# A change to a kernel

A Trainium2 kernel in raw Bass. Each change is traced through the code before it is run; then its result is given, and at the end why.

## The inputs

From the reference program:

~~~python
D_MODEL = 1024
BATCH = 1
SEQ = 2048
DEPTH = 1
DEC_BATCH = 8
DEC_SEQ = 4
PAST_LEN = 4096
PAGE_SIZE = 128
HEAD_DIM = 64
W_ATTN = D_MODEL // 2
N_HEADS_A = W_ATTN // HEAD_DIM
W_RG = D_MODEL - W_ATTN
N_RG_BLOCKS = 8
RG_BLOCK = W_RG // N_RG_BLOCKS
CONV_WIDTH = 4
RG_C = 8.0
Q_BLOCK = 128
N_GROUPS = 4
EXPERTS_PER_GROUP = 8
N_EXPERTS = N_GROUPS * EXPERTS_PER_GROUP
TOP_K = 2
D_EXPERT = D_MODEL // 2
EXPERT_BLOCK = 128
RMS_EPS = 1e-6
D_IN = 3 * W_ATTN + 2 * W_RG
SB_BIAS_NEAR = -2.0
SB_BIAS_FAR = -9.0
kernel_name = 'hymba_stickbreak_rglru_hmoe_step'
~~~

The reference program's inputs, by name, type and shape:

~~~text
x_prompt: float32 [1, 2048, 1024]
x_sample: float32 [8, 4, 1024]
cache_k: float32 [1, 320, 128, 8, 64]
cache_v: float32 [1, 320, 128, 8, 64]
state_conv: float32 [1, 8, 3, 512]
state_h: float32 [1, 8, 512]
page_table: int32 [8, 32]
c_prompt: float32 [1, 1024]
c_sample: float32 [8, 1024]
w_ada: float32 [1, 1024, 6144]
b_ada: float32 [1, 6144]
norm_mix: float32 [1, 1024]
norm_ffn: float32 [1, 1024]
w_in: float32 [1, 1024, 2560]
sb_bias: float32 [1, 8]
norm_attn: float32 [1, 8, 64]
conv_w: float32 [1, 4, 512]
conv_b: float32 [1, 512]
rg_wa: float32 [1, 8, 64, 64]
rg_ba: float32 [1, 512]
rg_wx: float32 [1, 8, 64, 64]
rg_bx: float32 [1, 512]
rg_lambda: float32 [1, 512]
norm_rg: float32 [1, 512]
w_out: float32 [1, 1024, 1024]
w_group: float32 [1, 1024, 4]
b_group: float32 [1, 4]
w_router: float32 [1, 1024, 32]
b_router: float32 [1, 32]
w1: float32 [1, 32, 1024, 512]
w3: float32 [1, 32, 1024, 512]
w2: float32 [1, 32, 512, 1024]
final_norm: float32 [1024]
~~~

## The kernel

This version passes the check below. Parts that the changes do not touch are left out, as marked.

~~~python
import math
from contextlib import ExitStack
import numpy as np
import concourse.bass as bass
from concourse import mybir
F32 = mybir.dt.float32
BF16 = mybir.dt.bfloat16
I32 = mybir.dt.int32
U32 = mybir.dt.uint32
ALU = mybir.AluOpType
ACT = mybir.ActivationFunctionType
AX_X = mybir.AxisListType.X
P = 128
# ... lines 14 to 16 left out
BS, TS = 8, 4
NS = BS * TS
NTOK = SEQ + NS
PAST, PAGE = 4096, 128
NPAGES = PAST // PAGE
NPHYS = 320
H, DH = 8, 64
WA = H * DH
WR = D - WA
FC = WR // P
CONV = 4
RGC = 8.0
NG, EPG = 4, 8
NE = NG * EPG
# ... lines 31 to 33 left out
STRIPS = 4
Q = P // STRIPS
UNITS = G // Q
# ... lines 37 to 43 left out
GRP = 512
NGRP = SEQ // GRP
TPG = GRP // P
NT = SEQ // P
# ... lines 48 to 52 left out
for _name, _rows in (("b_ada", 16), ("norm_mix", KC), ("conv_w", CONV * FC), ("conv_b", FC), ("rg_ba", FC),
                     ("rg_bx", FC), ("rg_lambda", FC), ("norm_rg", FC), ("norm_attn", FC)):
    VEC_ROWS[_name] = (_n, _rows)
# ... lines 56 to 61 stand in the diff
class Kit:
    def __init__(self, nc, stack, clears=True):
        self.nc, self.stack, self.sems = nc, stack, []
        if clears:
            stack.callback(self.clear)
    def sb(self, name, shape, dt=F32):
        return self.stack.enter_context(self.nc.sbuf_tensor(name, shape, dt))
    def ps(self, name, shape, dt=F32):
        return self.stack.enter_context(self.nc.psum_tensor(name, shape, dt))
    def sem(self, name):
        self.sems.append(self.nc.alloc_semaphore(name=name))
        return self.sems[-1]
# ... lines 74 to 82 left out
def modulation_phase(nc, io, keep, sems):
    with ExitStack() as stack:
# ... lines 85 to 106 left out
        ident, ones, cT = keep["ident"], keep["ones"], keep["cT"]
# ... lines 108 to 111 left out
        with nc.Block() as block:
            @block.sync
            def _(sp):
# ... lines 115 to 124 left out
            def _(pool):
# ... lines 126 to 141 left out
            def _(act):
                for name, (row, rows) in VEC_ROWS.items():
                    src = io[name][0]
                    if name in ("conv_w", "norm_attn"):
                        src = src.rearrange("j n -> (j n)")
# ... lines 147 to 173 left out
            def _(pe):
# ... lines 175 to 202 left out
            def _(dve):
# ... lines 204 to 269 left out
NJ = len(JOBS)
def emptied(n, engine):
    return sum(e == engine for _, e in JOBS[:n + 1])
def projection_phase(nc, io, keep, sems):
    with ExitStack() as stack:
        k = Kit(nc, stack)
        x_t, ssq, rstd = keep["x_t"], keep["ssq"], keep["rstd"]
        xnT, xr, xc, ra, ig, yb = (keep[n] for n in ("xnT", "xr", "xc", "ra", "ig", "yb"))
# ... lines 278 to 286 left out
        bank = [k.ps(f"bank{i}", [P, 512]) for i in range(8)]
# ... lines 288 to 290 left out
            k.sem(f"p2_{n}") for n in ("xc", "ga", "th", "m2", "m", "sig", "gp", "gy", "rg", "rq", "rt", "sum", "rgn"))
        st_q, st_v, st_k, st_kT, st_rg, s_stored = (
            k.sem(f"p2_st_{n}") for n in ("q", "v", "k", "kT", "rg", "all"))
        ident, ones, vecT, modT, w_in = (keep[n] for n in ("ident", "ones", "vecT", "modT", "w_in"))
# ... lines 295 to 309 left out
        rows = lambda name: io[name][0, 0].rearrange("(g j p) h d -> g p j (h d)", j=TPG, p=P)
        cols = lambda ap: ap.rearrange("(f p) (g t) -> g p f t", p=P, t=GRP)
        qT_d, kT_d, rgT_d = cols(io["qT_d"]), cols(io["kT_d"]), cols(io["rgT_d"])
        v_d, k_d = rows("v_prompt"), rows("k_prompt")
        with nc.Block() as block:
            @block.sync
            def _(sp):
# ... lines 317 to 354 left out
            def _(pe):
                for g in range(NGRP):
                    def free_bank(name):
                        n = g * NJ + JOB[name]
                        if n >= 8:
                            of, m = divmod(n - 8, NJ)
# ... lines 361 to 364 left out
                    for c in range(KC):
                        ps = free_bank(f"xT{c}")
# ... lines 367 to 369 left out
                    def product(name, parts):
                        ps = free_bank(name)
# ... lines 372 to 376 left out
                    for part in ("xr", "yb", "q"):
                        pe.wait_ge(sems[f"w_{part}"], 16)
                        for f in range(FC):
                            of = wcol[part] + f * P
# ... lines 381 to 385 left out
                    for part in ("v", "k"):
                        pe.wait_ge(sems[f"w_{part}"], 16)
                        of = wcol[part]
# ... lines 389 to 400 left out
            def _(act):
# ... lines 402 to 454 left out
            def _(dve):
# ... lines 456 to 525 left out
            def _(pool):
# ... lines 527 to 535 left out
def sample_projection_phase(nc, io, keep, sems):
    with ExitStack() as stack:
        k = Kit(nc, stack)
        xnT = keep["xnT_s"]
        proj = k.sb("proj_s", [P, 512])
        ext = k.sb("ext_s", [P, FC, BS, CONV - 1 + TS])
        xc, ra, ig, yb, gt, th, hs = (k.sb(f"{n}_s", [P, FC, NS]) for n in ("xc", "ra", "ig", "yb", "gt", "th", "hs"))
# ... lines 543 to 548 left out
        rrow = k.sb("rrow_s", [P, NS])
        EARLY, LOCAL = len(keep["slabs"]), 2
        slab = keep["slabs"] + [k.sb(f"slab3_{i}", [P, 4 * 512])[:, :] for i in range(LOCAL)]
# ... lines 552 to 559 stand in the diff
        ident, ones, vecT, modT, w_in, cT = (keep[n] for n in ("ident", "ones", "vecT", "modT", "w_in", "cT"))
# ... lines 561 to 568 stand in the diff
        with nc.Block() as block:
            @block.sync
            def _(sp):
                for i in range(EARLY, 2 * KC):
                    if i >= EARLY + LOCAL:
                        sp.wait_ge(s["free"], i - EARLY - LOCAL + 1)
# ... lines 575 to 588 left out
            def _(pool):
# ... lines 590 to 594 left out
                pool.wait_ge(s["row"], 2)
                pool.dma_start(io["k_sample"][0].rearrange("b t h d -> (b t) (h d)"), proj[96:96 + NS, :]).then_inc(s["ri"], 16)
                pool.dma_start(io["v_sample"][0].rearrange("b t h d -> (b t) (h d)"), v_row[:, :]).then_inc(s["ri"], 16)
# ... lines 598 to 603 stand in the diff
                for f in range(FC):
                    act.activation(ra[:, f, :], ps["g"][:, f * NS:f * NS + NS], ACT.Sigmoid, bias=vcol("rg_ba", f))
                    at = (FC + f) * NS
                    act.activation(ig[:, f, :], ps["g"][:, at:at + NS], ACT.Sigmoid, bias=vcol("rg_bx", f))
# ... lines 608 to 616 left out
                act.wait_ge(s["pv"], 1)
                act.activation(v_row[:, :], ps["pv"][0:NS, :], ACT.Copy).then_inc(s["row"], 1)
# ... lines 619 to 623 left out
            def _(pe):
# ... lines 625 to 628 left out
                mm.then_inc(s["pj"], 1)
                def modulation(group, first, last):
                    for c in range(first, last):
                        i = KC * group + c
                        pe.wait_ge(s_slab[i], 16)
                        for b in range(4):
                            mm = pe.matmul(ps[f"mod{group}"][32 * b:32 * b + 32, :], cT[:, c, :], slab[i][:, 512 * b:512 * b + 512],
                                           start=(c == 0), stop=(c == KC - 1), skip_group_check=True)
                        mm.then_inc(s["free"], 1)
                modulation(0, 0, 2)
                pe.wait_ge(s["pje"], 1)
# ... lines 640 to 645 stand in the diff
                    for f in range(FC):
                        at = (n * FC + f) * NS
                        mm = pe.matmul(ps["g"][:, at:at + NS], keep["w_gate"][:, n, f, :], xc[:, f, :], start=True, stop=True)
# ... lines 649 to 651 left out
                mm.then_inc(s["pv"], 1)
                modulation(1, 0, KC)
                pe.wait_ge(s["last"], 1)
                pe.wait_ge(s["row"], 2)
# ... lines 656 to 664 left out
            def _(dve):
# ... lines 666 to 668 left out
                dve.tensor_copy(proj[:, :], ps["pj"][:, :]).then_inc(s["pje"], 1)
                dve.wait_ge(s["pje"], 1)
                dve.nop().then_inc(s["row"], 1)
                part4 = lambda name: part(name).rearrange("p f (b t) -> p f b t", b=BS)
                dve.wait_ge(s["pT"], 1)
                dve.tensor_copy(ext[:, :, :, CONV - 1:], part4("xr"))
                dve.tensor_copy(yb[:, :, :], part("yb"))
                for tap in range(CONV):
                    dve.drain()
                    for f in range(FC):
# ... lines 679 to 682 left out
                        else:
                            dve.scalar_tensor_tensor(out=out, in0=ext[:, f, :, tap:tap + TS], scalar=w, in1=out,
                                                     op0=ALU.mult, op1=ALU.add)
                dve.drain().then_inc(s["xc"], 1)
                dve.tensor_tensor(gt[:, :, :], yb[:, :, :], yb[:, :, :], ALU.mult)
                dve.drain()
# ... lines 689 to 701 stand in the diff
                    if group == 0:
                        dve.wait_ge(s["bias"], 128)
                    dve.wait_ge(s["free"], KC * (group + 1))
                    dve.tensor_tensor(mod_rows[:, group, :], ps[f"mod{group}"][:, :], b_rows[:, group, :], ALU.add).then_inc(s["mrow"], 1)
# ... lines 706 to 731 left out
                dve.tensor_copy(conv_row[:, :], ps["pj"][0:NCONV, :]).then_inc(s["lrow"], 1)
                dve.tensor_copy(h_row[:, :], ps["pv"][0:BS + 1, :]).then_inc(s["lrow"], 1)
# ... lines 734 to 740 left out
def attention_phase(nc, io, keep, sems):
    PAIRS, TPAIRS, PPI = H // 2, NT // 2, 20
    ITEMS = [(pair, tp, c) for pair in range(PAIRS) for tp in range(TPAIRS) for c in range(tp // 2, -1, -1)]
    M = len(ITEMS)
    N = 4 * M
    PPC = 4
    CH = PPC * PAGE
# ... lines 748 to 768 stand in the diff
            EVENTS.append((("scores", unit), "act"))
    EVENT = {name: e for e, (name, _) in enumerate(EVENTS)}
    with ExitStack() as stack:
# ... lines 772 to 774 left out
        qT = [shared[:, SEQ * (2 + i):SEQ * (2 + i) + SEQ] for i in range(2)]
        vv = [k.sb(f"vv{i}", [P, NT, P]) for i in range(2)]
# ... lines 777 to 787 stand in the diff
        take_n, leave_n, left_n = k.sb("n_take", [P, TS]), k.sb("n_leave", [P, TS]), k.sb("n_left", [P, TS + 1])
        s_wT, wT_n = k.sb("s_wT", [P, PPC, P]), k.sb("n_wT", [4 * TS, P])
        wide_n, strip = k.sb("n_wide", [P, 4, TS]), k.sb("strip", [P, 4])
        v_new = k.sb("v_new", [4 * TS, WA])
# ... lines 792 to 800 left out
        ob = k.ps("ob", [P, 2, 2 * P])
        sob = k.ps("s_ob", [P, WA])
        s_set, s_z, s_lv, s_tk, s_in, s_sc, s_w, s_t, s_cd, s_ca, s_pv, s_o, s_fill = (
            k.sem(f"p4_{n}") for n in ("set", "z", "lv", "tk", "in", "sc", "w", "t", "cd", "ca", "pv", "o", "fill"))
        s_kq0, s_kq = k.sem("p4_kq_first"), [k.sem(f"p4_kq{i}") for i in range(2)]
# ... lines 806 to 812 stand in the diff
        def item(n):
            pair, tp, c = ITEMS[n // 4]
            tile, par = n % 4 // 2, n % 2
            t = 2 * tp + tile
            return pair, t, c, par, (P * (t % TPG + 1) if c == t // TPG else GRP)
        def turned(eng, *name):
            eng.wait_ge(s_t, EVENT[name] + 1)
        def copied(eng, *name):
            e = EVENT[name]
            engine = EVENTS[e][1]
# ... lines 823 to 833 stand in the diff
                def load(pair, start=0):
                    i, rows = pair % 2, slice(P * pair, P * pair + P)
                    if pair >= 2:
                        sp.wait_ge(s_z, 4 * PPI * (pair - 1))
                    sp.dma_start(qT[i][:, start:], io["qT_d"][rows, start:]).then_inc(s_kq[i], 16)
                    sp.dma_start(kT[i][:, start:], io["kT_d"][rows, start:]).then_inc(s_kq[i], 16)
                    if pair >= 2:
                        sp.wait_ge(s_pv, PPI * (pair - 1))
                    sp.dma_start(vv[i][:, :, :], io["v_prompt"][0, 0].rearrange("(t p) h d -> p t (h d)", p=P)[:, :, rows]).then_inc(s_v[i], 16)
                def zero_rows(piece):
                    for half in range(2):
# ... lines 845 to 850 stand in the diff
                    sp.dma_start(v_new[:, :], io["v_sample"][0, 4 * hb:4 * hb + 4].rearrange("b t h d -> (b t) (h d)")).then_inc(s_vn, 16)
                sp.dma_start(qT[0][:, 0:GRP], io["qT_d"][0:P, 0:GRP]).then_inc(s_kq0, 16)
                sp.dma_start(kT[0][:, 0:GRP], io["kT_d"][0:P, 0:GRP]).then_inc(s_kq0, 16)
                sp.dma_start(pages[:, :], io["page_table"].rearrange("(a b) n -> a (b n)", a=1)).then_inc(s_pg, 16)
                load(0, GRP)
                for j in range(4):
                    at = slice(32 * j, 32 * j + 32)
                    sp.dma_start(gain[at, :], io["norm_attn"][0].unsqueeze(1).to_broadcast([H, TS, DH])).then_inc(s_small, 16)
# ... lines 859 to 875 stand in the diff
                            if u == 2:
                                new_rows(1)
                            if u in (4, 8):
# ... lines 879 to 885 stand in the diff
                sp.dma_start(keep["rowsP"][:, :, :], io["mod_d"][0:1, :].to_broadcast([P, 4 * D])).then_inc(sems["rows"], 16)
                sp.wait_ge(s_spv, PPC * NU)
                sp.dma_start(keep["w_out"][:, 1, :, :], w_out_d[:, :, 512:1024]).then_inc(sems["w_out1"], 16)
                sp.wait_ge(s_fill, 48 * NE)
            @block.gpsimd
            def _(pool):
# ... lines 892 to 905 left out
                pool.affine_select(out=low[:, :], in_=low[:, :], compare_op=ALU.is_gt, fill=-1.0e30, base=0,
                                   pattern=[[-1, TS]], channel_multiplier=1)
                pool.affine_select(out=band[:, :, :], in_=band[:, :, :], compare_op=ALU.is_ge, fill=0.0, base=0,
                                   pattern=[[-32, 4], [-TS, H]], channel_multiplier=1)
                pool.drain()
# ... lines 911 to 925 stand in the diff
                    _, t, c, par, cols = item(n)
                    m = n // 4
                    turned(act, "turn", n)
                    if m >= 2:
# ... lines 930 to 940 stand in the diff
                        act.wait_ge(s_spv, PPC * u)
                    act.activation(s_wT[:, :, :], bank("w_turn", u)[:, :].rearrange("p (i q) -> p i q", i=PPC), ACT.Copy).then_inc(s_ca, 1)
                def scores(u):
                    turned(act, "scores", u)
# ... lines 945 to 948 left out
                    act.activation(s_take[:, :], z[:, :], ACT.Sigmoid, scale=SCALE, bias=bias[:, 0:1]).then_inc(s_ca, 1)
                def new_scores(hb):
# ... lines 951 to 957 left out
                    act.activation(take_n[:, :], z[:, 0:TS], ACT.Sigmoid, scale=SCALE, bias=bias[:, 0:1]).then_inc(s_ca, 1)
# ... lines 959 to 963 left out
                def outputs(m):
                    pair, tp, c = ITEMS[m]
                    if c == 0:
                        act.wait_ge(s_pv, m + 1)
                        act.activation(oT[:, pair, 2 * P * tp:2 * P * tp + 2 * P], ob[:, (pair * TPAIRS + tp) % 2, :], ACT.Copy).then_inc(s_o, 1)
# ... lines 969 to 981 stand in the diff
                        scores(u)
                    if p == 15 and u in (NY, NU):
                        normalise(u // NY - 1)
                    if n < N:
                        pair, _, _, par, cols = item(n)
                        head = 2 * pair + par
                        act.wait_ge(s_z, n + 1)
                        if n >= 4:
                            act.wait_ge(s_sc, n - 3)
                            turned(act, "turn", n - 4)
                        act.activation(leave[n % 4][:, 0:cols], zb[n % 3][:, 0:cols], ACT.Sigmoid, scale=-SCALE,
                                       bias=keep["nbiasP"][:, head:head + 1]).then_inc(s_lv, 1)
                        act.activation(take[n % 4][:, 0:cols], zb[n % 3][:, 0:cols], ACT.Sigmoid, scale=SCALE,
                                       bias=keep["biasP"][:, head:head + 1]).then_inc(s_tk, 1)
                for m in (M - 2, M - 1):
# ... lines 997 to 1028 stand in the diff
                        dve.wait_ge(s_nv, hb)
                    dve.tensor_copy(wT_n[:, :], bank("new_turn", hb)[0:4 * TS, 0:P]).then_inc(s_cd, 1)
                def new_scan(hb):
                    copied(dve, "new_scores", hb)
# ... lines 1033 to 1038 left out
                    dve.tensor_tensor(wide_n[:, :, :], strip[:, :].unsqueeze(2).to_broadcast([P, 4, TS]),
                                      take_n[:, :].unsqueeze(1).to_broadcast([P, 4, TS]), ALU.mult).then_inc(s_nw, 1)
# ... lines 1041 to 1050 left out
                def gather(hb):
                    dve.wait_ge(s_spv, PPC * NY * (hb + 1))
                    dve.tensor_tensor(o_all[:, :, :], sob[:, :].rearrange("p (h d) -> p h d", h=H),
                                      own[:, :].unsqueeze(2).to_broadcast([P, H, DH]), ALU.mult).then_inc(s_so, 1)
# ... lines 1055 to 1062 left out
                def out(hb):
                    turned(dve, "out", hb)
                    src = bank("out", hb)[0:DH, 0:P].rearrange("d (j f two q) -> d two f j q", j=4, f=FC, two=2)
                    for par in range(2):
                        dst = keep["oT_new"][64 * par:64 * par + 64, :, :].rearrange("d f (b t) -> d f b t", b=BS)
# ... lines 1068 to 1085 stand in the diff
                    if p == 18 and 0 <= u < NU:
                        scan(u)
                    if p == 14 and u in (NY, NU):
                        gather(u // NY - 1)
# ... lines 1090 to 1100 stand in the diff
                        dve.tensor_scalar(nbias[:, :], bias[:, :], -1.0, None, ALU.mult).then_inc(s_nb, 1)
                        dve.tensor_reduce(own[:, :], band[:, :, :].rearrange("p j h -> p h j"), AX_X, ALU.add)
                        dve.tensor_reduce(strip[:, :], band[:, :, :], AX_X, ALU.add)
# ... lines 1104 to 1108 left out
            def _(pe):
                pe.wait_ge(s_set, 1)
                def free(*name):
                    e = EVENT[name]
                    if e >= 3:
                        copied(pe, *EVENTS[e - 3][0])
                    return bank(*name)
                def scores(m, tile):
                    pair, tp, c = ITEMS[m]
                    t = 2 * tp + tile
                    diagonal = c == tp // 2
                    cols = item(4 * m + 2 * tile)[4]
                    if m == 0 and tile == 0:
                        pe.wait_ge(s_kq0, 32)
                    elif (m == 2 if pair == 0 else m % PPI == 0) and tile == 0:
                        pe.wait_ge(s_kq[pair % 2], 32 * (pair // 2) + 32)
                    n = 4 * m + 2 * tile
                    if n:
                        pe.wait_ge(s_tk, n - 1)
                    for par in range(2):
                        half = slice(64 * par, 64 * par + 64)
# ... lines 1130 to 1132 left out
                            mm.then_inc(s_z, 1)
                    if diagonal:
                        for par in range(2):
# ... lines 1136 to 1142 stand in the diff
                    mm.then_inc(s_t, 1)
                def values(m, half):
                    pair, tp, c = ITEMS[m]
# ... lines 1146 to 1151 left out
                    if half == 0:
                        if firsts:
                            if m:
                                pe.wait_ge(s_o, pair * TPAIRS + tp)
                            if tp == 0:
                                pe.wait_ge(s_v[pair % 2], 16 * (pair // 2) + 16)
                        copied(pe, "turn", 4 * m)
                        copied(pe, "turn", 4 * m + 3)
                    for j in chunks:
                        q0 = 0 if j * P < cols0 else P
                        for par in range(2):
                            mm = pe.matmul(o[64 * par:64 * par + 64, q0:2 * P], vv[pair % 2][:, c * TPG + j, 64 * par:64 * par + 64],
                                           wT[m % 2][par][:, j, :, :].rearrange("p i q -> p (i q)")[:, q0:2 * P],
# ... lines 1165 to 1187 stand in the diff
                    pe.wait_ge(s_sw, u + 1)
                    to = free("w_turn", u)
                    for i in range(PPC):
                        mm = pe.transpose(to[:, i * P:i * P + P], s_take[:, i * P:i * P + P], ident[:, :])
                    mm.then_inc(s_t, 1)
                def sample_values(u, i):
                    g = PPC * u + i
                    if i == 0:
                        copied(pe, "w_turn", u)
                    pe.wait_ge(s_vp[g % 2], 64 * (g // 2) + 64)
                    for j in range(4):
                        mm = pe.matmul(sob[32 * j:32 * j + 32, :], s_wT[:, i, 32 * j:32 * j + 32], vp[g % 2][:, j, :],
                                       start=False, stop=False, skip_group_check=True)
                    mm.then_inc(s_spv, 1)
# ... lines 1202 to 1220 left out
                def out(hb):
                    pe.wait_ge(s_on, hb + 1)
                    pe.transpose(free("out", hb)[0:DH, 0:P], o_row[:, :], ident[:, :]).then_inc(s_t, 1)
                scores(0, 0)
                for n in range(TICKS):
# ... lines 1226 to 1229 left out
                    u, p = place(n)
                    if p == 0 and u in (1, NY + 1):
                        new_turn(u // NY)
                    if p == 0 and u in (NY + 1, NU + 1):
# ... lines 1234 to 1241 stand in the diff
                        sample_scores(u)
                    if 6 <= n < N + 6 and n % 2 == 0:
# ... lines 1244 to 1251 stand in the diff
    b_r = k.sb("b_r", [P, RW])
    o_sq, o_rs = k.sb("o_sq6", [P, FC, P]), k.sb("o_rs6", [P, FC, P])
    heads = k.sb("heads", [P, P])
# ... lines 1255 to 1272 left out
    both = k.sb("both", [P, NE], BF16)
    cnt, place, pick = k.sb("cnt", [P, NE]), k.sb("place", [P, NE]), k.sb("pick", [P, NE])
# ... lines 1275 to 1290 left out
    s_sc = [k.sem(f"p6_sc_{i}") for i in range(3)]
    ident, oT = keep["ident"], keep["oT"]
    gates = keep["gates"]
    rows = {P: keep["rowsP"], NS: keep["rowsS"]}
# ... lines 1295 to 1297 left out
    size = [NS] + [P] * NT
# ... lines 1299 to 1316 left out
        for at, name in enumerate(("w1", "w3")):
# ... lines 1318 to 1341 left out
        for half in range(2):
# ... lines 1343 to 1462 left out
    def vector(dve):
# ... lines 1464 to 1475 left out
        def residual(i, half):
            n = size[i]
            cols = slice(half * 512, half * 512 + 512)
# ... lines 1479 to 1532 left out
            dve.tensor_tensor(both[p, :], h[p, 0, :], h[p, 1, :], ALU.add).then_inc(s["both"], 1)
# ... lines 1534 to 1553 left out
        dve.wait_ge(sems["rows"], 32)
# ... lines 1555 to 1619 left out
    def emptied(sp, which):
        if which == "oT":
            sp.wait_ge(s["fe"], NT)
        elif which == "w_out":
            sp.wait_ge(s["mm1"], NTL)
        elif which == "low":
            sp.wait_ge(s["mm1"], NTL)
            sp.wait_ge(s["x1"], NTL)
        elif which == "mid":
            sp.wait_ge(s["xn"], NTL)
            sp.wait_ge(s["lg"], NTL)
        else:
            for b in range(3):
                sp.wait_ge(s_sc[b], 64 * len(range(b, NTL, 3)))
    return sync, gpsimd, scalar, tensor, vector, emptied, gates_scalar, gates_vector
def experts_of(nc, io, keep, sems, k, emptied, gates_scalar, gates_vector):
    SLOTS = 3
# ... lines 1637 to 1646 left out
    PARTS = [(u, half) for u in range(UNITS) for half in range(2)]
    s_in = [k.sem(f"p7_in_u{u}_h{half}") for u, half in PARTS]
    s_w13 = [k.sem(f"p7_w13{i}") for i in range(SLOTS)]
    s_w2 = [k.sem(f"p7_w2{i}") for i in range(SLOTS)]
    src = {n: io[n][0] for n in ("w1", "w3", "w2")}
    def blocks_of(eng, e):
        return eng.value_load(keep["n_blocks"][0:1, e:e + 1], min_val=1, max_val=CAP // G - 1)
    def experts(eng, body, before=None):
        count = eng.alloc_register(f"blocks_{eng.engine.name}")
# ... lines 1656 to 1662 left out
        return eng.snap(count, min_val=NE, max_val=MAX_BLOCKS)
# ... lines 1664 to 1670 left out
        for landed in s_in:
# ... lines 1672 to 1704 left out
        def part(buffer, row, u, half):
            return pool.dma_start(x_in[64 * half:64 * half + 64, buffer, u * (XW // 2):(u + 1) * (XW // 2)].rearrange("p a n -> p (a n)"),
                                  in_strips(io[f"xs_d{half}"], row, u))
# ... lines 1708 to 1722 left out
        for at, (u, half) in enumerate(PARTS):
            part(slice(0, 1), 0, u, half).then_inc(s_in[at], 16)
        pool.wait_ge(sems["placed"], 1)
        count = pool.alloc_register("blocks_loaded")
# ... lines 1727 to 1742 left out
        for landed in s_in:
# ... lines 1744 to 1857 left out
        both = [k.ps(f"both8{i}", [P, D]) for i in range(SETS)]
# ... lines 1859 to 1862 left out
        rows = {P: keep["rowsP"], NS: keep["rowsS"]}
        dest_u, gates = keep["ydest_u"], keep["gates"]
        y_out = io["y_prompt"][0]
        size = [NS] + [P] * NT
# ... lines 1867 to 1949 left out
        keep = {
            "ident": k.sb("ident", [P, P]), "ones": k.sb("ones", [P, P]), "eps": k.sb("eps", [P, 1]),
            "vecT": k.sb("vecT", [P, NVEC]), "biasP": k.sb("biasP", [P, H]), "nbiasP": k.sb("nbiasP", [P, H]),
        }
        keep["q_blk"] = k.sb("q_blk", [P, BS, H // 2, H * TS])
        keep["kT_new"] = k.sb("kT_new", [P, FC, NS])
# ... lines 1956 to 2029 left out
~~~

## The check

Each version is built for the chip and then run in the instruction-level simulator with its race detector on. The run must end, and the outputs must be finite and agree with the reference within bounds. A version can fail by a data race, a semaphore race, a deadlock, NaN or inf, wrong values, a read of memory that it has not written, or a refusal by the build. The simulator fills memory that was never written with NaN and refuses most reads of bytes that still belong to an earlier tile.

## Change 1, to the kernel above

~~~diff
--- before.py
+++ after.py
@@ -56,6 +56,7 @@
     _n += _rows
 NVEC = _n
 SHIFT1, SCALE1 = 0, KC
+TURNED = 4
 WCOL = {"q": 0, "k": WA, "v": 2 * WA, "xr": 3 * WA, "yb": 3 * WA + WR}
 def ds(start, size):
     return bass.ds(start, size)
@@ -552,8 +553,9 @@
         slab += slab[0:2 * KC - EARLY - LOCAL]
         b_rows = k.sb("b_rows", [P, 2, 512])
         mod_rows = k.sb("mod_rows3", [P, 2, 512])
-        ps = {n: k.ps(f"ps3_{n}", [P, 512]) for n in ("pj", "pv", "pT", "g", "rms", "mod0", "mod1")}
-        s = {n: k.sem(f"p3_{n}") for n in ("pj", "pv", "pje", "pT", "ext", "row", "xc",
+        proj_c = k.sb("proj_c", [P, 512])
+        ps = {n: k.ps(f"ps3_{n}", [P, 512]) for n in ("pj", "pv", "pT", "pC", "g", "rms", "mod0", "mod1")}
+        s = {n: k.sem(f"p3_{n}") for n in ("pj", "pv", "pje", "pce", "pT", "pC", "ext", "row", "xc",
                                             "gate", "ri", "th", "m2", "m", "gp", "sig", "h", "last", "lastT", "rg", "rq", "rms",
                                             "rt", "lrow", "st", "bias", "mrow", "free")}
         s_slab = [sems[f"slab{i}"] for i in range(EARLY)] + [k.sem(f"p3_slab{i}") for i in range(EARLY, 2 * KC)]
@@ -561,8 +563,8 @@
         PARTS = ("xr", "yb", "q", "k")
         w_ada = io["w_ada"][0].rearrange("(c p) n -> c p n", p=P)
         seqs = lambda t: t[:, :, :].rearrange("p f (b t) -> p f b t", b=BS)
-        def part(name):
-            return ps["pT"][:, :].rearrange("p (f j t) -> p f j t", f=FC, j=4)[:, :, PARTS.index(name), :]
+        def part(name, of="pT"):
+            return ps[of][:, :].rearrange("p (f j t) -> p f j t", f=FC, j=4)[:, :, PARTS.index(name), :]
         def vcol(name, n):
             r = VEC_ROWS[name][0] + n
             return vecT[:, r:r + 1]
@@ -598,6 +600,9 @@
                 pool.wait_ge(s["ri"], 32)
             @block.scalar
             def _(act):
+                act.wait_ge(s["pje"], 1)
+                act.activation(proj_c[:, :].rearrange("p (c s n) -> p c s n", c=FC, s=STRIPS),
+                               proj[:, :].rearrange("p (s c n) -> p c s n", c=FC, s=STRIPS), ACT.Copy).then_inc(s["pce"], 1)
                 act.wait_ge(s["gp"], 1)
                 act.activation(gt[:, :, :], gt[:, :, :], ACT.Sigmoid, scale=GELU_OUT).then_inc(s["sig"], 1)
                 act.wait_ge(s["gate"], 1)
@@ -640,6 +645,10 @@
                 for f in range(FC):
                     mm = pe.transpose(ps["pT"][:, f * P:f * P + P], proj[:, f * P:f * P + P], ident[:, :])
                 mm.then_inc(s["pT"], 1)
+                pe.wait_ge(s["pce"], 1)
+                for f in range(FC):
+                    mm = pe.transpose(ps["pC"][:, f * P:f * P + P], proj_c[:, f * P:f * P + P], ident[:, :])
+                mm.then_inc(s["pC"], 1)
                 modulation(0, 2, KC)
                 pe.wait_ge(s["xc"], 1)
                 for n in range(2):
@@ -689,13 +698,14 @@
                 dve.tensor_scalar(gt[:, :, :], gt[:, :, :], GELU_IN, 1.0, ALU.mult, ALU.add)
                 dve.drain()
                 dve.tensor_tensor(gt[:, :, :], gt[:, :, :], yb[:, :, :], ALU.mult).then_inc(s["gp"], 1)
-                dve.tensor_copy(seqs(keep["kT_new"]), part4("k"))
-                for pair in range(H // 2):
-                    for half in range(2):
-                        rows = slice(64 * half, 64 * half + 64)
-                        c0 = (2 * pair + half) * TS
-                        dve.tensor_copy(keep["q_blk"][rows, :, pair, c0:c0 + TS],
-                                        part("q")[rows, pair, :].rearrange("p (b t) -> p b t", b=BS))
+                dve.wait_ge(s["pC"], 1)
+                dve.tensor_copy(keep["kT_new"][:, :, :], part("k", "pC"))
+                for f in range(FC):
+                    for strip in range(STRIPS):
+                        rows = slice(Q * strip, Q * strip + Q)
+                        c0 = (2 * strip + f // 2) * TS
+                        dve.tensor_copy(keep["q_blk"][rows, :, f, c0:c0 + TS],
+                                        part("q", "pC")[rows, f, :].rearrange("p (b t) -> p b t", b=BS))
                 dve.wait_ge(s["sig"], 1)
                 dve.tensor_tensor(yb[:, :, :], yb[:, :, :], gt[:, :, :], ALU.mult)
                 def modulation(group):
@@ -748,21 +758,21 @@
     NY = PAST // CH
     NU = 2 * NY
     FIRST, WINDOW, TICKS = 3, 19, N + 8
+    PAGES = [(j, i) for j in range(4) for i in range(PPC)]
+    SLOTS, VALUES = 8, (4, 7, 10, 13)
     def place(n):
         return divmod(n - FIRST, WINDOW) if n >= FIRST else (-1, 0)
     EVENTS = []
     for n in range(TICKS):
         unit, p = place(n)
         if 2 <= n < N + 2:
-            EVENTS.append((("turn", n - 2), "dve" if (n - 2) % 4 == 0 else "act"))
+            EVENTS.append((("turn", n - 2), "act"))
         if p == 0 and unit in (1, NY + 1):
             EVENTS.append((("new_turn", unit // NY), "dve"))
         if p == 0 and unit in (NY + 1, NU + 1):
             EVENTS.append((("out", unit // NY - 1), "dve"))
         if p == 2 and 1 <= unit <= NU:
             EVENTS.append((("w_turn", unit - 1), "act"))
-        if p < 4 * FC and 0 <= unit < NU:
-            EVENTS.append((("k_turn", unit, p), "dve" if p in (3, 7, 11) else "act"))
         if p == 16 and unit in (0, NY):
             EVENTS.append((("new_scores", unit // NY), "act"))
         if p == 17 and 0 <= unit < NU:
@@ -777,11 +787,11 @@
         mask, identb = k.sb("mask", [P, P], BF16), k.sb("identb", [P, P], BF16)
         zeros = k.sb("zeros", [P, D // 2])
         take = [k.sb(f"take{i}", [P, GRP]) for i in range(4)]
-        leave = [k.sb(f"leave{i}", [P, GRP]) for i in range(4)]
+        leave = [k.sb(f"leave{i}", [P, GRP + 1]) for i in range(4)]
         left = [k.sb(f"left{i}", [P, GRP + 1]) for i in range(4)]
         wT = [[k.sb(f"wT{i}{par}", [P, 4, 2, P]) for par in range(2)] for i in range(2)]
         pages = k.sb("pages", [1, BS * NPAGES], I32)
-        kp = [keep["w_out"][:, 0, PPC * i:PPC * i + PPC, :] for i in range(2)]
+        kp = [keep["w_out"][:, 0, i, :] for i in range(SLOTS)]
         vp = [keep["w_out"][:, 1, PPC * i:PPC * i + PPC, :] for i in range(2)]
         kTs = [keep["rows_mem"][j // 2][:, 2 * (j % 2):2 * (j % 2) + 2, :].rearrange("p a (b n) -> p (a b) n", n=CH) for j in range(4)]
         s_take, s_leave, s_left = k.sb("s_take", [P, CH]), k.sb("s_leave", [P, CH]), k.sb("s_left", [P, CH + 1])
@@ -806,7 +816,8 @@
         s_v = [k.sem(f"p4_v{i}") for i in range(2)]
         s_pg, s_small, s_vn, s_band, s_nb, s_sw, s_nw, s_spv, s_nv, s_so, s_os, s_rs, s_on = (
             k.sem(f"p5_{n}") for n in ("pg", "small", "vn", "band", "nb", "sw", "nw", "spv", "nv", "so", "os", "rs", "on"))
-        s_kp = [k.sem(f"p5_k{i}") for i in range(2)]
+        s_kp = [k.sem(f"p5_k{i}") for i in range(SLOTS)]
+        s_kd, s_wp = k.sem("p5_kd"), k.sem("p5_wp")
         s_vp = [k.sem(f"p5_v{i}") for i in range(2)]
         ident, oT = keep["ident"], keep["oT"]
         cache = {name: io[name][0].rearrange("n p h d -> n p (h d)") for name in ("cache_k", "cache_v")}
@@ -823,11 +834,14 @@
             eng.wait_ge(s_ca if engine == "act" else s_cd, sum(other == engine for _, other in EVENTS[:e + 1]))
         def bank(*name):
             return tb[EVENT[name] % 3]
-        def page(eng, which, dst, sem, u, j):
-            first = (4 * (u // NY) + j) * NPAGES + (NY - 1 - u % NY) * PPC
-            for i in range(PPC):
-                number = eng.value_load(pages[0:1, first + i:first + i + 1], min_val=0, max_val=NPHYS - 1)
-                eng.dma_start(dst[:, i, :], cache[which][ds(number, 1)].rearrange("a p n -> (a p) n")).then_inc(sem, 16)
+        def page(eng, u, j, i):
+            at = (4 * (u // NY) + j) * NPAGES + (NY - 1 - u % NY) * PPC + i
+            return eng.value_load(pages[0:1, at:at + 1], min_val=0, max_val=NPHYS - 1)
+        def k_page(u, p):
+            g = 4 * PPC * u + p
+            return kp[g % SLOTS], s_kp[g % SLOTS], (g // SLOTS + 1) * (16 * STRIPS)
+        def keys(j, f):
+            return kTs[j].rearrange("p f n -> p (f n)").rearrange("p (b f r) -> p f b r", f=FC, r=Q)[:, f]
         with nc.Block() as block:
             @block.sync
             def _(sp):
@@ -845,6 +859,8 @@
                         sp.dma_start(io[f"xs_d{half}"][piece * CAP:piece * CAP + G, :], zeros[0:G, :]).then_inc(s_fill, 16)
                     sp.dma_start(io["ys_d"][piece * Y_PIECE:piece * Y_PIECE + Y_PIECE, :].rearrange("(r t) (h n) -> r (t h) n", t=2, h=2),
                                  zeros[0:Y_PIECE // 2, :].unsqueeze(1).to_broadcast([Y_PIECE // 2, 4, D // 2])).then_inc(s_fill, 16)
+                def emptied(u, p):
+                    sp.wait_ge(s_kd, 4 * PPC * u + p + 1)
                 def new_rows(hb):
                     if hb:
                         sp.wait_ge(s_nv, hb)
@@ -859,17 +875,21 @@
                     sp.dma_start(bias[at, :], io["sb_bias"][0].unsqueeze(1).unsqueeze(2).to_broadcast([H, TS, 1])).then_inc(s_small, 16)
                 sp.wait_ge(s_pg, 16)
                 for u in range(NU):
-                    for j in range(4):
-                        g = 4 * u + j
-                        if g >= 2:
-                            turned(sp, "k_turn", (g - 2) // 4, 4 * ((g - 2) % 4) + FC - 1)
-                        page(sp, "cache_k", kp[g % 2], s_kp[g % 2], u, j)
-                        if g == 1:
+                    for p, (j, i) in enumerate(PAGES):
+                        g = 4 * PPC * u + p
+                        if g >= SLOTS:
+                            emptied(*divmod(g - SLOTS, 4 * PPC))
+                        dst, landed, _ = k_page(u, p)
+                        src = cache["cache_k"][ds(page(sp, u, j, i), 1)]
+                        for strip in range(STRIPS):
+                            sp.dma_start(dst[:, strip * P:strip * P + P],
+                                         src[:, strip * Q:strip * Q + Q, :].rearrange("a t (s n) -> s (a t) n", n=P)).then_inc(landed, 16)
+                        if g == SLOTS - 1:
                             new_rows(0)
                             sp.wait_ge(s_set, 1)
-                        if j == 1 and u:
+                        if p == 2 * PPC - 1 and u:
                             zero_rows(2 * u - 1)
-                        if j == 3:
+                        if p == 4 * PPC - 1:
                             zero_rows(2 * u)
                             if u == 1:
                                 load(1)
@@ -879,7 +899,7 @@
                                 load(u // 4 + 1)
                 zero_rows(2 * NU - 1)
                 w_out_d = io["w_out"][0].rearrange("(c p) n -> p c n", p=P)
-                turned(sp, "k_turn", NU - 1, 4 * FC - 1)
+                sp.wait_ge(s_kd, TURNED * PPC * NU)
                 sp.dma_start(keep["w_out"][:, 0, :, :], w_out_d[:, :, 0:512]).then_inc(sems["w_out0"], 16)
                 turned(sp, "scores", NU - 1)
                 sp.dma_start(keep["rowsS"][:, :, :], io["mod_d"][1:, :].unsqueeze(1).to_broadcast([BS, TS, 4 * D])).then_inc(sems["rows"], 16)
@@ -911,15 +931,29 @@
                 pool.affine_select(out=band[:, :, :], in_=band[:, :, :], compare_op=ALU.is_ge, fill=0.0, base=TS - 1,
                                    pattern=[[32, 4], [TS, H]], channel_multiplier=-1)
                 pool.drain().then_inc(s_band, 1)
-                pool.wait_ge(s_pg, 16)
-                for g in range(PPC * NU):
+                def v_pages(g, samples):
                     u, i = divmod(g, PPC)
                     if g >= 2:
                         pool.wait_ge(s_spv, g - 1)
-                    for j in range(4):
-                        at = (4 * (u // NY) + j) * NPAGES + (NY - 1 - u % NY) * PPC + i
-                        number = pool.value_load(pages[0:1, at:at + 1], min_val=0, max_val=NPHYS - 1)
-                        pool.dma_start(vp[g % 2][:, j, :], cache["cache_v"][ds(number, 1)].rearrange("a p n -> (a p) n")).then_inc(s_vp[g % 2], 16)
+                    for j in samples:
+                        pool.dma_start(vp[g % 2][:, j, :], cache["cache_v"][ds(page(pool, u, j, i), 1)].rearrange("a p n -> (a p) n")).then_inc(s_vp[g % 2], 16)
+                def weights(n):
+                    cols = item(n)[4]
+                    pool.wait_ge(s_tk, n + 1)
+                    pool.wait_ge(s_sc, n + 1)
+                    pool.tensor_tensor(take[n % 4][:, 0:cols], take[n % 4][:, 0:cols], left[n % 4][:, 1:cols + 1], ALU.mult).then_inc(s_wp, 1)
+                pool.wait_ge(s_pg, 16)
+                for g in range(2):
+                    v_pages(g, range(4))
+                for n in range(TICKS):
+                    if n % 2 == 0 and 0 <= n - 1 < N:
+                        weights(n - 1)
+                    for late, samples in ((1, (0, 1)), (2, (2, 3))):
+                        u, p = place(n - late)
+                        if p in VALUES and 1 <= u <= NU:
+                            g = PPC * (u - 1) + VALUES.index(p) + 2
+                            if g < PPC * NU:
+                                v_pages(g, samples)
             @block.scalar
             def _(act):
                 def turn(n):
@@ -930,11 +964,6 @@
                         act.wait_ge(s_pv, m - 1)
                     act.activation(wT[m % 2][par][:, 0:cols // P, t % 2, :], bank("turn", n)[:, 0:cols].rearrange("p (j q) -> p j q", q=P),
                                    ACT.Copy).then_inc(s_ca, 1)
-                def k_turn(u, p):
-                    turned(act, "k_turn", u, p)
-                    if u:
-                        turned(act, "scores", u - 1)
-                    act.activation(kTs[p // FC][:, p % FC, :], bank("k_turn", u, p)[:, :], ACT.Copy).then_inc(s_ca, 1)
                 def w_turn(u):
                     turned(act, "w_turn", u)
                     if u:
@@ -969,13 +998,11 @@
                 for n in range(TICKS + 1):
                     if n % 4 == 2 and 8 <= n < N:
                         outputs(n // 4 - 2)
-                    if 0 <= n - 3 < N and (n - 3) % 4:
+                    if 0 <= n - 3 < N:
                         turn(n - 3)
                     u, p = place(n - 1)
                     if p == 2 and 1 <= u <= NU:
                         w_turn(u - 1)
-                    if p < 4 * FC and p not in (3, 7, 11) and 0 <= u < NU:
-                        k_turn(u, p)
                     if p == 16 and u in (0, NY):
                         new_scores(u // NY)
                     if p == 17 and 0 <= u < NU:
@@ -997,32 +1024,37 @@
                     outputs(m)
             @block.vector
             def _(dve):
+                def multiplied(n):
+                    dve.wait_ge(s_wp if n % 2 else s_w, n // 2 + 1)
                 def first(n):
                     _, t, c, _, cols = item(n)
-                    if n >= 4:
-                        dve.wait_ge(s_w, n - 3)
                     if c == t // TPG:
+                        if n >= 4:
+                            multiplied(n - 4)
                         dve.memset(left[n % 4][:, cols:cols + 1], 1.0).then_inc(s_in, 1)
+                def scanned(n):
+                    _, t, c, _, cols = item(n)
+                    dve.wait_ge(s_lv, n + 1)
+                    if c == t // TPG:
+                        dve.wait_ge(s_in, sum(item(m)[2] == item(m)[1] // TPG for m in range(n + 1)))
+                        size, carry = cols, left[n % 4][:, cols:cols + 1]
                     else:
-                        dve.tensor_copy(left[n % 4][:, GRP:], left[n % 4][:, 0:1]).then_inc(s_in, 1)
+                        multiplied(n - 4)
+                        size, carry = GRP + 1, left[n % 4][:, 0:1]
+                    dve.tensor_tensor_scan(left[n % 4][:, 0:size][:, ::-1], leave[n % 4][:, 0:size][:, ::-1], leave[n % 4][:, 0:size][:, ::-1],
+                                           carry, ALU.mult, ALU.bypass).then_inc(s_sc, 1)
                 def weights(n):
                     cols = item(n)[4]
                     dve.wait_ge(s_tk, n + 1)
                     dve.wait_ge(s_sc, n + 1)
                     dve.tensor_tensor(take[n % 4][:, 0:cols], take[n % 4][:, 0:cols], left[n % 4][:, 1:cols + 1], ALU.mult).then_inc(s_w, 1)
-                def turn(n):
-                    _, t, c, par, cols = item(n)
-                    m = n // 4
-                    turned(dve, "turn", n)
-                    if m >= 2:
-                        dve.wait_ge(s_pv, m - 1)
-                    dve.tensor_copy(wT[m % 2][par][:, 0:cols // P, t % 2, :],
-                                    bank("turn", n)[:, 0:cols].rearrange("p (j q) -> p j q", q=P)).then_inc(s_cd, 1)
                 def k_turn(u, p):
-                    turned(dve, "k_turn", u, p)
+                    rows, landed, count = k_page(u, p)
+                    j, i = PAGES[p]
+                    dve.wait_ge(landed, count)
                     if u:
                         turned(dve, "scores", u - 1)
-                    dve.tensor_copy(kTs[p // FC][:, p % FC, :], bank("k_turn", u, p)[:, :]).then_inc(s_cd, 1)
+                    dve.transpose(kTs[j].rearrange("p f n -> p (f n)")[:, i * GRP:i * GRP + GRP], rows).then_inc(s_kd, 1)
                 def new_turn(hb):
                     turned(dve, "new_turn", hb)
                     if hb:
@@ -1068,18 +1100,19 @@
                         last = dve.tensor_copy(dst[:, :, 4 * hb:4 * hb + 4, :], src[:, par])
                     last.then_inc(s_cd, 1)
                 dve.memset(left_n[:, TS:], 1.0)
+                for i in range(4):
+                    dve.memset(leave[i][:, GRP:], 1.0)
+                dve.drain()
                 first(0)
                 for n in range(TICKS + 1):
-                    if 0 <= n - 3 < N and (n - 3) % 4 == 0:
-                        turn(n - 3)
                     u, p = place(n - 1)
                     if p == 0 and u in (1, NY + 1):
                         new_turn(u // NY)
                     if p == 0 and u in (NY + 1, NU + 1):
                         out(u // NY - 1)
-                    if p in (3, 7, 11) and 0 <= u < NU:
+                    if p < 4 * PPC and 0 <= u < NU:
                         k_turn(u, p)
-                    if 0 <= n - 1 < N:
+                    if 0 <= n - 1 < N and n % 2:
                         weights(n - 1)
                     if p == 17 and u in (0, NY):
                         new_scan(u // NY)
@@ -1090,11 +1123,7 @@
                     if p == 17 and u in (NY, NU):
                         scaled(u // NY - 1)
                     if n < N:
-                        _, t, c, _, cols = item(n)
-                        dve.wait_ge(s_lv, n + 1)
-                        dve.wait_ge(s_in, n + 1)
-                        dve.tensor_tensor_scan(left[n % 4][:, 0:cols][:, ::-1], leave[n % 4][:, 0:cols][:, ::-1], leave[n % 4][:, 0:cols][:, ::-1],
-                                               left[n % 4][:, cols:cols + 1], ALU.mult, ALU.bypass).then_inc(s_sc, 1)
+                        scanned(n)
                     if n == 1:
                         dve.wait_ge(s_small, 16 * 8)
                         dve.wait_ge(s_band, 1)
@@ -1136,7 +1165,7 @@
                             pe.matmul(zb[(n + par) % 3][:, cols - P:cols], identb[:, :], mask[:, :], start=False, stop=True).then_inc(s_z, 1)
                 def turn(n):
                     cols = item(n)[4]
-                    pe.wait_ge(s_w, n + 1)
+                    pe.wait_ge(s_wp if n % 2 else s_w, n // 2 + 1)
                     to = free("turn", n)
                     for j in range(cols // P):
                         mm = pe.transpose(to[:, j * P:j * P + P], take[n % 4][:, j * P:j * P + P], ident[:, :])
@@ -1165,23 +1194,13 @@
                                            start=(firsts and j == 0), stop=(last and j == cols1 // P - 1), skip_group_check=True)
                     if chunks[-1] == cols1 // P - 1:
                         mm.then_inc(s_pv, 1)
-                def k_turn(u, p):
-                    j, f = p // FC, p % FC
-                    g = 4 * u + j
-                    if f == 0:
-                        pe.wait_ge(s_kp[g % 2], 64 * (g // 2) + 64)
-                    to = free("k_turn", u, p)
-                    for i in range(PPC):
-                        mm = pe.transpose(to[:, i * P:i * P + P], kp[g % 2][:, i, f * P:f * P + P], ident[:, :])
-                    mm.then_inc(s_t, 1)
                 def sample_scores(u):
                     hb = u // NY
-                    copied(pe, "k_turn", u, 11)
-                    copied(pe, "k_turn", u, 15)
+                    pe.wait_ge(s_kd, TURNED * PPC * (u + 1))
                     z = free("scores", u)
                     for f in range(FC):
                         for j in range(4):
-                            mm = pe.matmul(z[32 * j:32 * j + 32, :], keep["q_blk"][:, 4 * hb + j, f, :], kTs[j][:, f, :],
+                            mm = pe.matmul(z[32 * j:32 * j + 32, :], keep["q_blk"][:, 4 * hb + j, f, :], keys(j, f),
                                            start=(f == 0), stop=(f == FC - 1), skip_group_check=True)
                     mm.then_inc(s_t, 1)
                 def w_turn(u):
@@ -1234,8 +1253,6 @@
                         out(u // NY - 1)
                     if p == 2 and 1 <= u <= NU:
                         w_turn(u - 1)
-                    if p < 4 * FC and 0 <= u < NU:
-                        k_turn(u, p)
                     if p == 16 and u in (0, NY):
                         new_scores(u // NY)
                     if p == 17 and 0 <= u < NU:
@@ -1244,8 +1261,8 @@
                         values((n - 6) // 4, (n - 6) % 4 // 2)
                     if p == 3 and u in (1, NY + 1):
                         new_values(u // NY)
-                    if p in (4, 7, 10, 13) and 1 <= u <= NU:
-                        sample_values(u - 1, (p - 4) // 3)
+                    if p in VALUES and 1 <= u <= NU:
+                        sample_values(u - 1, VALUES.index(p))
 def router(nc, io, keep, sems, k):
     w_out = keep["w_out"]
     w_r = k.sb("w_r", [P, KC, RW])
~~~

### Trace

1. Hunks in order.
- `TURNED = 4`, a count multiplier.
- Phase 3: new SBUF `proj_c` [128,512], new PSUM `pC`, semaphores `pce` and `pC`; `part` takes a bank name.
- ACT writes `proj_c`; PE transposes it into `pC`; DVE fills `kT_new` and `q_blk` from `pC`.
- Attention: `k_turn` leaves EVENTS, and every `turn` copy goes to ACT.
- `leave` grows to 513 columns; `kp` becomes eight one-page slots, with eight `s_kp`; `s_kd` and `s_wp` are new.
- SP loads each page by four strip DMAs. Pool interleaves value pages with the odd `weights`.
- DVE: `first`, `scanned`, even `weights`, and `k_turn` by `dve.transpose`; `turn` removed.
- PE: `turn` waits, `sample_scores` on `keys(j, f)`; `k_turn` removed; `VALUES` named.

2. Phase 3 space and order. PSUM has eight [128,512] fp32 tensors, 8 × 2 KiB = 16 KiB, exactly the eight banks. `proj_c` adds 2 KiB of SBUF; the total cannot be formed from the printed lines. ACT waits `pje` 1, which the DVE copy into `proj` raises; PE waits `pce` 1; DVE waits `pC` 1. PE has already issued the `pT` transposes, and DVE needs only `pT` before that point, so no cycle. ACT's two APs have three free dims, [4,4,32], in SBUF.

3. Do query and key layouts agree? `proj_c` column 128c+32s+n holds feature 128s+32c+n. After transpose f, partition 32s+n of `pC` holds feature 128s+32f+n, and its columns hold 32·part+t. Its head is 2s + f//2, and `c0 = (2 * strip + f // 2) * TS` places it there. `kT_new` uses the same order, so new scores contract consistently. Old positions outside the written ones must be zero; the clear of `q_blk` is left out, and the former sparse writes needed it too.

4. The cached keys. The strip DMA puts token 32·strip+t, feature 128s+n, at partition 32s+t, column 128·strip+n. Source [4,32,128] and destination [128,128] have equal element counts and the same order; the unchanged `gain` load likewise pairs [8,4,64] with [32,64]. The Trainium skill says the Vector transpose works on independent 32×32 blocks from SBUF to SBUF. Block (s, strip, b) becomes partition 32s+r, column 512i+128·strip+32b+t, with feature 128s+32b+r. `keys(j, f)` reads columns 128B+32f+r with B = 4i+strip, so tokens come out as 128i+32·strip+r in order, 512 of them. That is the feature order of step 3. Values agree.

5. Page slots. `s_kp` gains 4 × 16 = 64 per load; `count` is 64 for g=0, 128 for g=8, and 64·32 = 2048 for g=255. SP before g=8 calls `emptied(0, 0)`, which waits `s_kd` 1; before g=255 it waits 248. No slot has two loads in flight. Final waits are 4·4·16 = 256 = 16 turns × 16 units. `kTs` reuse: `turned(dve, "scores", u - 1)` covers PE's reads. PE waits 16(u+1), so all four samples are turned.

6. Can SP stall the loop? `load(2)` at u=4, p=15 waits `s_z` 80 and `s_pv` 20, reached around PE tick 84; DVE first needs g=80 at loop 99. `load(3)` needs `s_pv` 40, around tick 164 to 168; g=144 is needed at loop 175. `new_rows(1)` waits a result of unit 1, long past at u=2. No cycle.

7. Event counts. PE order within a tick is turn, new_turn, out, w_turn, new_scores, scores, the order of EVENTS as far as printed. ACT at loop n copies turn n-3, then tick n-1's other events, in that same order. DVE counts only new_turn and out, again in order. `copied(pe, "turn", 4 * m + 3)` now covers all four copies. Does losing `k_turn` leave bank reuse too tight? The densest tick is 174: turn 172, new_turn, out. `out` needs turn 171, copied at ACT loop 174. Tick 175's turn 173 needs turn 172, first in ACT loop 175. Tick 176's turn 174 needs new_turn, at DVE loop 175, which must also give `weights(174)`. Each points back to earlier PE work. Closed.

8. Split weights. DVE runs them at odd n, so for items 0, 2, …, 318; Pool at even n, items 1, 3, …, 319. `n // 2 + 1` gives 1 for items 0 and 1, and 160 for 318 and 319. Pool's operands are SBUF fp32, which it may access. PE's `turn` waits the matching semaphore. ACT rewrites `take[n % 4]` only after turn n-4, which followed the multiplication.

9. The scan. For a continuing tile the first reversed element is `leave[:, 512]`, set to 1.0 and drained before use; state is carry × 1, so `left[:, 512]` becomes the carry, as the removed copy did. Is the carry in column 0 clobbered? The output reaches column 0 last, while the initial value belongs before the first step. Is it visible, given the Trainium skill's warning that the drain between Vector ops does not secure a same-engine read after write? `multiplied(n - 4)` waits a weights instruction that itself waited `s_sc` n-3, directly on DVE or through Pool. It also protects readers of `left`. ITEMS descend in c, so n-4 is the same tile and head with c+1.

10. Diagonal starts. `first` waits `multiplied(n - 4)`, sets column `cols`, and increments `s_in`; `scanned` waits the number of diagonal items up to n. Items 0 to 7 are all diagonal and give 1 to 8; item 8 (tp=2, c=1) is also diagonal, and 12 (c=0) is not, so 12 continues from 8. The later calls of `first` are left out. ACT overwrites `leave` only after `s_sc` n-3.

11. Pool's value pages. g=0 and 1 precede the loop. u=1, index 0 gives g=2, waiting `s_spv` 1, which is `sample_values(0, 0)` one tick back; the last, g=63, comes at u=16, p=7 (tick 314). Each gets two plus two DMAs, 64 per load, and reuse follows PE's read. Does this block `weights`? At Pool loop n the wait is on PE tick n-1 or n-2; PE tick n-1 needs Pool weights only from loop n-2. DVE's scan n needs Pool loop n-2 at the latest. No cycle.

12. Weighing. Layouts, counts, bank reuse and cross-engine waits all close. The riskiest access is the 513-column scan with its carry in column 0 of its own output, closed by `multiplied(n - 4)` and the 1.0 column. What stays open is builder acceptance of the [128,16,32] moving operand and the fp32 block transpose, plus phase 3 space; no printed line contradicts them. The forecast is a pass.

Verdict before the run: it passes the check (chance of passing: 82 in 100).

### Result

The version passed the check. It also gave the right result on a Trainium2 chip.

## Why change 1 passed

A near version failed with a data race:

~~~text
PsumBankConflict: PSUM bank conflict (core 0): Activation READ(ps3_pj) and the earlier DVE READ(ps3_pj) both use PSUM bank 0, partitions 0-31, and nothing orders them: the earlier instruction is DVE instruction #264 and engine Activation is only synchronized with DVE instructions through #261.
Prior Instruction I-2498 : DVE TensorCopy wait:S[p3_pj]>=1 out=[dt.float32@proj_s_set:[[512, 128], [1, 512]]] in=[dt.float32@ps3_pj_set:[[512, 128], [1, 512]]]  update:S[p3_pje]++1
[cut]
~~~

From that version to this one:

~~~diff
--- before.py
+++ after.py
@@ -601,7 +601,7 @@
             @block.scalar
             def _(act):
-                act.wait_ge(s["pj"], 1)
+                act.wait_ge(s["pje"], 1)
                 act.activation(proj_c[:, :].rearrange("p (c s n) -> p c s n", c=FC, s=STRIPS),
-                               ps["pj"][:, :].rearrange("p (s c n) -> p c s n", c=FC, s=STRIPS), ACT.Copy).then_inc(s["pce"], 1)
+                               proj[:, :].rearrange("p (s c n) -> p c s n", c=FC, s=STRIPS), ACT.Copy).then_inc(s["pce"], 1)
                 act.wait_ge(s["gp"], 1)
                 act.activation(gt[:, :, :], gt[:, :, :], ACT.Sigmoid, scale=GELU_OUT).then_inc(s["sig"], 1)
~~~

The easiest place to break is the new ScalarE reshuffle in the sample projection. Its data start in `ps["pj"]`, and VectorE already reads that PSUM bank in `dve.tensor_copy(proj[:, :], ps["pj"][:, :]).then_inc(s["pje"], 1)`.

This version has ScalarE run `act.wait_ge(s["pje"], 1)` and read `proj`, which is SBUF. So ScalarE touches no part of that bank here, and the wait puts its read after the copy that fills `proj`. PE then waits for `pce`, and DVE for `pC`, before they use the rearranged data.

The near version waited for `s["pj"]` and read `ps["pj"]`. The message names that pair: Activation READ(ps3_pj) against the earlier DVE READ(ps3_pj), I-2498, bank 0, partitions 0-31, with nothing ordering them. Both reads were released by the same `pj` increment.

The rule that decides it is in the message and in the Trainium skill's PSUM page, and the two agree: two engines may not use one bank and quadrant at once, two reads included. The page reports `PSUM_COLLISION` and mostly wrong data for colliding readers on trn2. The near version on a chip: not run. The difference changes the wait and the source together, so no run separates their effects.

The trace in hindsight. The forecast was right. Step 2 decided it, with "ACT waits `pje` 1, which the DVE copy into `proj` raises". It checked the order of that handoff, but did not raise the PSUM bank shared by two readers, the risk that the near version met. Step 12 ranked the 513-column scan as riskiest instead; that scan also holds.

The recounts agree: eight PSUM tensors, 256 key turns, `count` 2048 at g=255, tick 174 with three events, and 160 weights on each side.

The pass settles step 12's doubts on the moving operand, the fp32 block transpose and phase 3 space. Step 3's clear of `q_blk` and step 10's later calls of `first` rested on left-out lines; the right output supports them.

To carry over. When a change gives a second engine data that another engine is already reading out of a PSUM bank, check that the two reads are ordered or that the second takes the SBUF copy after its semaphore, since two reads of one bank and quadrant also conflict.
